# A change to a kernel

A Trainium2 kernel in Tile. Each change is traced through the code before it is run; then its result is given, and at the end why.

## The inputs

From the reference program:

~~~python
D_MODEL = 1024
BATCH = 1
SEQ = 512
DEPTH = 1
DEC_BATCH = 8
DEC_SEQ = 4
PAST_LEN = 4096
PAGE_SIZE = 128
PLE_DIM = 256
D_FF = 2816
EPS = 1e-6
SSD_HEADS = 16
SSD_HEADDIM = 64
SSD_DINNER = SSD_HEADS * SSD_HEADDIM
SSD_STATE = 128
SSD_GROUPS = 2
CONV_W = 4
SSD_CHUNK = 128
CONV_DIM = SSD_DINNER + 2 * SSD_GROUPS * SSD_STATE
HG_HEADS = 8
HG_DK = 128
HG_DV = 128
HG_WIDTH = HG_HEADS * HG_DV
HG_CHUNK = 16
D_MIX = SSD_DINNER + HG_WIDTH
D_IN_PROJ = SSD_DINNER + CONV_DIM + SSD_HEADS + 2 * HG_HEADS * HG_DK + 2 * HG_WIDTH
kernel_name = "hymba_ssd_hgrn2_macaron_step"
_drawn_inputs = setup_inputs
def setup_inputs(seed: int = 0) -> dict:
    key = jax.random.key(seed)
    ks = iter(jax.random.split(key, 40))
    f32 = jnp.float32
    nrm = lambda shape, s: jax.random.normal(next(ks), shape, f32) * s
    gain = lambda shape: 1.0 + nrm(shape, 0.02)
    dt0 = jnp.exp(jax.random.uniform(next(ks), (DEPTH, SSD_HEADS), f32, np.log(1e-3), np.log(1e-1)))
    return {
        "x_prompt": nrm((BATCH, SEQ, D_MODEL), 1.0),
        "x_sample": nrm((DEC_BATCH, DEC_SEQ, D_MODEL), 1.0),
        "state_conv": nrm((DEPTH, DEC_BATCH, CONV_W - 1, CONV_DIM), 1.0),
        "state_ssm": nrm((DEPTH, DEC_BATCH, SSD_HEADS, SSD_HEADDIM, SSD_STATE), 0.1),
        "state_hgrn": nrm((DEPTH, DEC_BATCH, HG_HEADS, HG_DK, HG_DV), 0.3),
        "p_prompt": nrm((DEPTH, BATCH, SEQ, PLE_DIM), 1.0),
        "p_sample": nrm((DEPTH, DEC_BATCH, DEC_SEQ, PLE_DIM), 1.0),
        "norm_ffn1": gain((DEPTH, D_MODEL)),
        "w_ffn1_up": nrm((DEPTH, D_MODEL, 2 * D_FF), D_MODEL ** -0.5),
        "w_ffn1_down": nrm((DEPTH, D_FF, D_MODEL), D_FF ** -0.5),
        "norm_mix": gain((DEPTH, D_MODEL)),
        "w_in": nrm((DEPTH, D_MODEL, D_IN_PROJ), D_MODEL ** -0.5),
        "conv_w": nrm((DEPTH, CONV_W, CONV_DIM), CONV_W ** -0.5),
        "conv_b": nrm((DEPTH, CONV_DIM), 0.02),
        "dt_bias": dt0 + jnp.log(-jnp.expm1(-dt0)),
        "a_log": jnp.log(jax.random.uniform(next(ks), (DEPTH, SSD_HEADS), f32, 1.0, 16.0)),
        "d_skip": gain((DEPTH, SSD_HEADS)),
        "ssd_norm": gain((DEPTH, SSD_DINNER)),
        "hg_lb_logits": nrm((DEPTH + 1, HG_HEADS * HG_DK), 0.1),
        "hg_norm": gain((DEPTH, HG_WIDTH)),
        "w_out": nrm((DEPTH, D_MIX, D_MODEL), D_MIX ** -0.5),
        "norm_ffn2": gain((DEPTH, D_MODEL)),
        "w_ffn2_up": nrm((DEPTH, D_MODEL, 2 * D_FF), D_MODEL ** -0.5),
        "w_ffn2_down": nrm((DEPTH, D_FF, D_MODEL), D_FF ** -0.5),
        "norm_ple": gain((DEPTH, D_MODEL)),
        "w_ple_gate": nrm((DEPTH, D_MODEL, D_MODEL), D_MODEL ** -0.5),
        "w_ple_proj": nrm((DEPTH, PLE_DIM, D_MODEL), PLE_DIM ** -0.5),
        "ple_post_norm": gain((DEPTH, D_MODEL)),
        "norm_final": gain((D_MODEL,)),
    }
def setup_inputs(seed=0):
    import zlib
    import numpy as np
    out = dict(_drawn_inputs(seed))
    spreads = {}
    factors = {'norm_ffn1': 4.821,
     'd_skip': 38.844,
     'ssd_norm': 28.65,
     'hg_norm': 46.838,
     'norm_ffn2': 8.0,
     'norm_ple': 64.0,
     'ple_post_norm': 64.0,
     'norm_final': 7.473}
    for name, (base, spread) in spreads.items():
        noise = np.random.default_rng([zlib.crc32(name.encode()), seed]).standard_normal(out[name].shape)
        drawn = base * np.exp(spread * noise) if base else spread * noise
        out[name] = __import__('jax').numpy.asarray(drawn.astype(out[name].dtype))
    for name, factor in factors.items():
        out[name] = (out[name] * factor).astype(out[name].dtype)
    return out
~~~

## The kernel

This version passes the check below. Parts that the changes do not touch are left out, as marked.

~~~python
from contextlib import ExitStack
import numpy as np
import concourse.bass as bass
import concourse.tile as tile
from concourse import mybir
from concourse._compat import with_exitstack
F32 = mybir.dt.float32
F32R = mybir.dt.float32r
BF16 = mybir.dt.bfloat16
AF = mybir.ActivationFunctionType
ALU = mybir.AluOpType
PSUM = bass.MemoryType.PSUM
DRAM = bass.MemoryType.DRAM
P = 128
T = 544
TP = 512
TS_ = 32
HN = 272
NB = 8
KD = 8
NFF = 22
NH = 8
EPS = 1e-6
NHB = 19
VEC = {}
# ... lines 26 to 31 left out
NVEC = _o
CST = {}
# ... lines 34 to 38 left out
NCST = _o
@with_exitstack
def body(ctx, tc, xT, pT, hconv, hssm, hhg, vecs, csts, w1u, w1d, w_in, w_dt, w_o, w2u, w2d, w_pg, w_pp,
         y_o, conv_o, ssmp_o, hgp_o, ssms_o, hgs_o):
    nc = tc.nc
    V, A, G, PE = nc.vector, nc.scalar, nc.gpsimd, nc.tensor
    def after(ins, prev):
        if prev is not None:
            tc.add_manual_dep(ins.ins, prev.ins.name,
                              mybir.DependencyInfo(mybir.DependencyClass.NoSync, mybir.DependencyReason.DATA),
                              reason="issue order")
    pinned, chain = [False], {}
    def pin(ins):
        if pinned[0]:
            after(ins, chain.get(ins.ins.engine))
            chain[ins.ins.engine] = ins
        return ins
    def tt(out, a, b, op, eng=None):
        pin((eng or V).tensor_tensor(out=out, in0=a, in1=b, op=op))
    def stt(out, a, s, b, op0, op1):
        pin(V.scalar_tensor_tensor(out=out, in0=a, scalar=s, in1=b, op0=op0, op1=op1))
    def ts(out, a, s1, op0, s2=None, op1=None, eng=None):
        if s2 is None:
            pin((eng or V).tensor_scalar(out=out, in0=a, scalar1=s1, scalar2=None, op0=op0))
        else:
            pin((eng or V).tensor_scalar(out=out, in0=a, scalar1=s1, scalar2=s2, op0=op0, op1=op1))
    def cp(out, a):
        pin(A.copy(out, a))
    def mm(out, w, x, **kw):
        pin(PE.matmul(out, w, x, **kw))
    tabled = [None, False]
    def act(out, in_, f, scale=1.0, bias=0.0, **kw):
        ins = pin(A.activation(out=out, in_=in_, func=f, scale=scale, bias=bias, **kw))
        if tabled[1] and f not in (AF.Copy, AF.Square):
            after(ins, tabled[0])
            tabled[0] = ins
    def f32(t):
        return t.bitcast(F32)
    const = ctx.enter_context(tc.tile_pool(name="const", bufs=1))
    xwp = ctx.enter_context(tc.tile_pool(name="xwp", bufs=1))
    wp = ctx.enter_context(tc.tile_pool(name="wp", bufs=3))
    dram = ctx.enter_context(tc.tile_pool(name="dram", bufs=1, space=DRAM))
    cst = const.tile([P, NCST], F32, name="cst")
    vec = const.tile([P, NVEC], F32, name="vec")
    ones = const.tile([P, P], F32, name="ones")
    epsc = const.tile([P, 1], F32, name="epsc")
    cdk = const.tile([P, 192], F32, name="cdk")
    dcs8 = const.tile([P, NH, 12], F32, name="dcs8")
# ... lines 87 to 89 left out
    G.memset(epsc, EPS)
    def vc(name, i):
        o = VEC[name][0] + i
        return vec[:, o:o + 1]
    def vs(name, a=0, b=None):
        o, w = VEC[name]
        return vec[:, o + a:o + (w if b is None else b)]
    def cs(name):
        o, w = CST[name]
        return cst[:, o:o + w]
    big = ctx.enter_context(tc.tile_pool(name="big", bufs=2, space=PSUM))
    sm = ctx.enter_context(tc.tile_pool(name="sm", bufs=4, space=PSUM))
    def small():
        return sm.tile([P, 512], F32, name="ps_s", tag="s")
    def slab(src, n=KD, parts=1):
        raw = wp.tile([P, 8, P], F32, name="wraw", tag="wraw", bufs=2)
        hi = wp.tile([P, 8, P], F32R, name="whi", tag="whi")
        lo = wp.tile([P, 8, P], F32R, name="wlo", tag="wlo")
        for i in range(parts):
            s = slice(i * n // parts, (i + 1) * n // parts)
            nc.sync.dma_start(raw[:, s], src[:, s])
            cp(hi[:, s], raw[:, s])
            tt(lo[:, s], raw[:, s], f32(hi[:, s]), ALU.subtract)
        return hi, lo
    def diag8(a):
        return bass.AP(tensor=a.tensor, offset=a.offset, ap=[a.ap[0], [40, 4], [1, 8]])
    BORD = (0, 2, 4, 6, 1, 3, 5, 7)
    def mm6(ps, whi, wlo, xhi, xlo, start, stop, m=P):
        seq = ((whi, xhi), (whi, xlo), (wlo, xhi))
        for n, (w, x) in enumerate(seq):
            for hf in range(2):
                mm(ps[:m, hf, :HN], w, x[:, hf * HN:(hf + 1) * HN], start=start and n == 0,
                          stop=stop and n == 2)
    def h2(t):
        return t.rearrange("p (a b) -> p a b", a=2)
    def new_xw(tag):
        return xwp.tile([P, T], F32R, name=tag, tag="xw", bufs=16)
    def split(src, scale):
        hi = new_xw("xwh")
        lo = new_xw("xwl")
        act(hi, src, AF.Copy, scale=scale)
        stt(lo, src, scale, f32(hi), ALU.mult, ALU.subtract)
        return hi, lo
    def inv_rms(out, srcs, n):
        for _ in inv_rms2(out, srcs, n):
            pass
    def inv_rms2(out, srcs, n, pss=None):
        pq = pss[0] if pss else small()
        offs = (0, P, 2 * P, 3 * P, T - P)
        for c, o in enumerate(offs):
            for i, src in enumerate(srcs):
                mm(pq[:, c:c + 1], src[:, o:o + P], ones[:, 0:1], start=i == 0, stop=i == len(srcs) - 1)
        ra = wp.tile([P, 8], F32, name="ra", tag="ra", bufs=2)
        act(ra[:, 0:5], pq[:, 0:5], AF.Sqrt, scale=1.0 / n, bias=epsc)
        pin(V.reciprocal(ra[:, 0:5], ra[:, 0:5]))
        yield
        pr, pt = pss[1:] if pss else (small(), small())
        for c in range(4):
            mm(pr[:, c * P:(c + 1) * P], ra[:, c:c + 1].to_broadcast([P, P]), cs("ident"), start=True, stop=True)
        mm(pt[:, :TS_], ra[:, 4:5].to_broadcast([P, P]), cs("ident")[:, P - TS_:], start=True, stop=True)
        cp(out[:, :TP], pr)
        cp(out[:, TP:], pt[:, :TS_])
    def rms_split(xs, nname):
        return [split(xs[k], vc(nname, k)) for k in range(KD)]
    def rms_two(xs, fp):
        accs = []
        for k in range(KD):
            sq = fp.tile([P, T], F32, name="sq", tag="h")
            act(sq, xs[k], AF.Square)
            if k in (0, 4):
                accs.append(sq)
            else:
                tt(accs[-1], accs[-1], sq, ALU.add, eng=G if k < 4 else V)
        return accs
    def rms_sq(xs, sqp, pool_adds=6, ring=False, tmp=None):
        acc = None
        for k in range(KD):
            if ring:
                sq = sqp.tile([P, T], F32, name="sq", tag="h")
            elif k:
                sq = (tmp or sqp).tile([P, T], F32, name="sq", tag="sq", bufs=2)
            else:
                sq = sqp.tile([P, T], F32, name="sq", tag="sqa", bufs=1)
            act(sq, xs[k], AF.Square)
            if acc is None:
                acc = sq
            else:
                tt(acc, acc, sq, ALU.add, eng=G if k < pool_adds else V)
        return acc
    def new_r():
        return xwp.tile([P, T], F32, name="r", tag="r", bufs=1)
    def rms_r(acc):
        r = new_r()
        inv_rms(r, acc, 1024)
        return r
    def product(ps, w, x, start):
        (hi, lo), o = w
        for n in range(3):
            for k in range(4):
                xh, xl = x[k // 2]
                mm(ps, (lo if n == 2 else hi)[:, o + k], (xl if n == 1 else xh)[:, k % 2],
                   start=start and k == 0 and n == 0, stop=k == 3 and n == 2, skip_group_check=not start)
    def ffn(xs, nname, wu, wd, fp, ht, acc=None, load=None, side=iter(())):
        pinned[0] = True
        chain.clear()
        X = {}
        taken = [0]
        def slot(nm, dt=F32):
            return ht(nm, dt).rearrange("p (a b) -> p a b", a=2)
        def cut(t, hi, lo):
            cp(hi, t)
            tt(lo, t, f32(hi), ALU.subtract)
            return hi, lo
        def put(key, i, t):
            if taken[0] < 8:
                hi = xwp.tile([P, 2, HN], F32R, name="bh", tag="xw", bufs=16)
                lo = xwp.tile([P, 2, HN], F32R, name="bl", tag="xw", bufs=16)
            else:
                hi, lo = [fp.tile([P, 2, HN], F32R, name="bx", tag="xw2", bufs=12) for _ in range(2)]
            taken[0] += 1
            X.setdefault(key, [None, None])[i] = cut(t, hi, lo)
        def wtile(pool, nm, n=8, **kw):
            return pool.tile([P, n, P], F32R, name=nm, tag=nm, **kw)
        def raw(nm, n, bufs):
            return fp.tile([P, n, P], F32, name=nm, tag=nm, bufs=bufs)
        W = {}
        def w_load(j):
            r1, r2 = raw("r1", 8, 1), raw("r2", 8, 1)
            r4 = wp.tile([P, 8, P], F32, name="wraw", tag="wraw", bufs=2)
            nc.sync.dma_start(r2[:, 0:4], wu[j][:, 8:12])
            nc.sync.dma_start(r4[:, 0:4], wu[j][:, 12:16])
            nc.sync.dma_start(r1, wu[j][:, 0:8])
            W[j] = {"r": (r1, r2, r4)}
        def w_s1(j):
            r1, r2, r4 = W[j]["r"]
            tt(r2[:, 4:8], r2[:, 0:4], r4[:, 0:4], ALU.add, eng=G)
        def w_c2(j):
            W[j][5] = cut(W[j]["r"][1][:, 4:8], wtile(fp, "w5h", 4, bufs=1), wtile(fp, "w5l", 4, bufs=1)), 0
        def w_s3(j):
            r1, r2, r4 = W[j]["r"]
            r3 = raw("r3", 8, 1)
            W[j]["r3"] = r3
            tt(r3.rearrange("p (a b) c -> p a (b c)", a=2), r2.rearrange("p (a b) c -> p a (b c)", a=2),
               r1[:, 0:4].rearrange("p b c -> p (b c)").unsqueeze(1).to_broadcast([P, 2, 512]), ALU.subtract)
        def w_s4(j):
            r1, r2, r4 = W[j]["r"]
            tt(r4[:, 4:8], r1[:, 4:8], W[j]["r3"][:, 4:8], ALU.subtract, eng=G)
        def w_c1(j):
            c = cut(W[j]["r"][0], wtile(wp, "whi"), wtile(wp, "wlo"))
            W[j][1], W[j][2] = (c, 0), (c, 4)
        def w_c3(j):
            c = cut(W[j]["r3"], wtile(fp, "w3h", bufs=1), wtile(fp, "w3l", bufs=1))
            W[j][7], W[j][6] = (c, 0), (c, 4)
        def w_c4(j):
            c = cut(W[j]["r"][2], wtile(wp, "whi"), wtile(wp, "wlo"))
            W[j][4], W[j][3] = (c, 0), (c, 4)
        hs = [None] * NFF
        rr = [None]
        def new_h(j):
            hs[j] = (ht("hh", F32R), ht("hl", F32R))
            return hs[j]
        blocks, plain, tq, accs = {}, [], [], []
        def block(kp, half):
            t = slot("b")
            for q in range(2):
                src, n = xs[2 * kp + q][:, half * HN:(half + 1) * HN], vc(nname, 2 * kp + q)
                if half:
                    act(t[:, q], src, AF.Copy, scale=n)
                else:
                    ts(t[:, q], src, n, ALU.mult)
            blocks[kp, half] = t
            return t
        def squares(kp):
            for k in (2 * kp, 2 * kp + 1):
                sq = ht("sq", F32)
                act(sq, xs[k], AF.Square)
                if k in (0, 4):
                    accs.append(sq)
                else:
                    tt(accs[-1], accs[-1], sq, ALU.add)
        def plain_mm(ps, kp, whi, wlo):
            xx = [X[1 if kp < 2 else 2][kp % 2], plain[kp] if kp < 2 else X[3][kp % 2]]
            for k in range(2):
                for q in range(2):
                    for n in range(3):
                        for hf in range(2):
                            mm(ps[q][hf], (wlo if n == 2 else whi)[q][:, 2 * kp + k], xx[hf][n == 1][:, k],
                               start=kp == 0 and k == 0 and n == 0, stop=kp == 3 and k == 1 and n == 2)
        def wide(nm):
            return fp.tile([P, T], F32, name=nm, tag=nm, bufs=1 if nm == "s12" else 2)
        def take(ps, *tags):
            out = []
            for q in range(2):
                t = wide(tags[q]) if tags[q] else ht("raw", F32)
                for hf in range(2):
                    cp(t[:, hf * HN:(hf + 1) * HN], ps[q][hf])
                out.append(t)
            return out
# ... lines 288 to 300 left out
        def two(nm):
            return [big.tile([P, 2, 512], F32, name=nm, tag="big") for _ in range(2)]
        def halves(t):
            return [[i[:, 0, :HN], i[:, 1, :HN]] for i in t]
        w0r = [wp.tile([P, 8, P], F32, name="wraw", tag="wraw", bufs=2) for _ in range(2)]
# ... lines 306 to 330 left out
        def combo(n, i):
            t[n, i] = slot("t")
            x, y = {1: (blocks[i, 1], blocks[i, 0]), 2: (blocks[2 + i, 1], t.get((1, i))),
                    3: (blocks[i, 1], blocks[2 + i, 1]), 4: (blocks[2 + i, 0], t.get((2, i)))}[n]
            tt(t[n, i], x, y, ALU.subtract)
# ... lines 336 to 340 left out
        w3r = [wp.tile([P, 8, P], F32, name="wraw", tag="wraw", bufs=2) for _ in range(2)]
# ... lines 342 to 378 left out
        pt = small()
# ... lines 380 to 382 left out
        w3h = [wtile(wp, "whi"), wtile(fp, "w3h", bufs=1)]
        w3l = [wtile(wp, "wlo"), wtile(fp, "w3l", bufs=1)]
# ... lines 385 to 418 left out
        def dn_prep():
            if todo and not ready:
                m, s0, n = todo.pop(0)
                rw = raw("dr", 4, 1)
                nc.sync.dma_start(rw[:, :n], wd[m, :, s0:s0 + n])
                hi, lo = wtile(fp, "dh", 4, bufs=2), wtile(fp, "dl", 4, bufs=2)
                cut(rw[:, :n], hi[:, :n], lo[:, :n])
                ready.append((m, s0, n, hi, lo))
        def dn_run():
            if ready:
                m, s0, n, hi, lo = ready.pop(0)
                ps = big.tile([P, 2, 512], F32, name="ps_dn", tag="big")
                for k in range(n):
                    mm6(ps, hi[:, k], lo[:, k], hs[s0 + k][0], hs[s0 + k][1], k == 0, k == n - 1)
                out.append((m, ps))
        def dn_out():
            while out:
                m, ps = out.pop(0)
                stt(h2(xs[m]), ps[:, :, :HN], 0.5, h2(xs[m]), ALU.mult, ALU.add)
# ... lines 438 to 440 left out
        def step(j, s):
            for i in steps.get((j, s), ()):
                next(early[i])
        def h_parts(j):
            g, s53 = st[j]["g"], st[j]["s53"]
            a = st[j]["a"]
            tt(g[:, HN:], g[:, HN:], s53[:, :HN], ALU.mult)
            tt(g[:, :HN], g[:, :HN], a[:, :HN], ALU.mult)
            cut(g, *new_h(j))
        def aside(j):
            if j > 4:
                next(side, None)
        def gate(o):
            act(o["g"], o["g"], AF.Silu)
            tt(o["g"], o["g"], rr[0], ALU.mult, eng=G)
        def period(j):
# ... lines 457 to 472 left out
            ed = big.tile([P, 2, 512], F32, name="ps_ed", tag="big")
# ... lines 474 to 494 left out
            if j - 2 in GROUPS:
                todo.extend((m, j - 5, 4) for m in range(KD))
            product(ed[:, 0, :HN], w[2], X[2], True)
            cp(v["s12"][:, HN:], a[:, :HN])
            if nxt:
                w_s3(nxt)
# ... lines 501 to 515 left out
            v["g"] = g
            tt(h2(g), h2(v["s12"]), ed[:, :, :HN], ALU.add)
            tt(g, g, rr[0], ALU.mult)
            dn_run()
        GROUPS = {3: 4, 7: 4, 11: 4, 15: 4, NFF - 1: 6}
# ... lines 521 to 523 left out
        def last_slab(m):
            hi, lo = slab(wd[m, :, s0:NFF], n)
            ps = big.tile([P, 2, 512], F32, name="ps_dn", tag="big")
            return ps, hi, lo
# ... lines 528 to 531 left out
        def part(t, ks):
            ps, hi, lo = t
            for k in ks:
                mm6(ps, hi[:, k], lo[:, k], hs[s0 + k][0], hs[s0 + k][1], k == 0, k == n - 1)
        ts_ = tail
        aside(NFF)
        part(ts_[0], range(n - 1))
        gate(o)
        cp(o["s53"][:, HN:], o["a"][:, :HN])
        tt(o["s53"][:, :HN], o["s53"][:, :HN], o["s53"][:, HN:], ALU.add, eng=G)
        tail.append(last_slab(1))
        product(o["a"][:, :HN], W[NFF - 1][4], X[4], False)
# ... lines 544 to 546 left out
        aside(NFF)
        for _ in side:
            pass
        pinned[0] = False
        for m in range(KD):
            t = ts_[m] if m < 2 else last_slab(m)
            part(t, range(n - 1, n) if m < 2 else range(n))
            stt(h2(xs[m]), t[0][:, :, :HN], 0.5, h2(xs[m]), ALU.mult, ALU.add)
    x_sp = dram.tile([KD, P, T], F32, name="x_sp")
    acs_d = dram.tile([5, 16, P], F32, name="acs_d")
    bk_d = dram.tile([2, TS_, P], F32, name="bk_d")
    xst_d = dram.tile([2, TS_, 512], F32, name="xst_d")
    vst_d = dram.tile([NH, TS_, 2 * P], F32, name="vst_d")
    with tc.tile_pool(name="f1", bufs=NHB, reuse_waits="tile") as fp:
        xs = []
        for k in range(KD):
            xs.append(fp.tile([P, T], F32, name=f"x{k}", bufs=1))
        def load_x(kp):
            for k in (2 * kp, 2 * kp + 1):
                nc.sync.dma_start(xs[k], xT[k])
            if kp == 3:
                nc.sync.dma_start(cst, csts)
        def hring(nm, dt):
            return fp.tile([P, T], dt, name=nm, tag="h")
        ffn(xs, "n_f1", w1u, w1d, fp, hring, load=load_x)
        for k in range(KD):
            nc.scalar.dma_start(x_sp[k], xs[k])
        xw = rms_split(xs, "n_mix")
        r = rms_r(rms_two(xs, fp))
    def hs2(fp, nm, dt=F32):
        return fp.tile([P, 512], dt, name=nm, tag="u", bufs=6)
    def ssm_updates(fp, ht, tmp):
        for g in range(2):
            xde = ht("xde", F32)[:, :512]
            bk = ht("bk", F32R)
            bkf, Bh = f32(bk[:, :P]), bk[:, P:2 * P]
            for i in range(4):
                nc.sync.dma_start(xde[32 * i:32 * i + 32], xst_d[g])
                nc.sync.dma_start(bkf[32 * i:32 * i + 32], bk_d[g])
            yield
            yield
            yield
            xst = tmp()
            Bk = fp.tile([P, P], F32, name="Bks", tag="Bks", bufs=1)
            cp(Bh, bkf)
            cp(xst, xde)
            cp(Bk, f32(Bh))
            tt(xst[64:], xde[64:], f32(xst[64:]), ALU.subtract)
            for i in (32, 96):
                tt(Bk[i:i + 32], bkf[i:i + 32], f32(Bh[i:i + 32]), ALU.subtract)
            yield
            for b in range(NB):
                h0 = ht("h0", F32)[:, :512]
                nc.sync.dma_start(h0, hssm[g, b])
                yield
                h3 = h0.rearrange("p (h q) -> p h q", q=64)
                o = 64 + 16 * b + 8 * g
                tt(h3, h3, cdk[:, o:o + 8].unsqueeze(2).to_broadcast([P, 8, 64]), ALU.mult)
                Bm = fp.tile([P, P], F32R, name="Bm", tag="Bm", bufs=1)
                ts(Bm, Bk, cs("bmask")[:, b:b + 1], ALU.mult)
                yield
                pu = small()
                mm(pu, Bm, xst, start=True, stop=True)
                yield
                tt(h0, h0, pu, ALU.add)
                nc.sync.dma_start(ssms_o[g, b], h0)
                yield
    def hg_update(xp, h, hf, st):
        if hf == 0:
# ... lines 616 to 618 left out
            vst = xp.tile([P, 2, P], F32R, name="vst", tag="vst", bufs=2)
            A.copy(vst, vsf)
            for i in (32, 96):
                tt(vst[i:i + 32, 0], vsf[i:i + 32, 0], f32(vst[i:i + 32, 0]), ALU.subtract)
# ... lines 623 to 638 left out
    with tc.tile_pool(name="ma", bufs=20, reuse_waits="tile") as ap:
        def ring(nm, dt=F32):
            return ap.tile([P, T], dt, name=nm, tag="a")
        def proj(src):
            hi, lo = slab(src)
            ps = big.tile([P, 2, 512], F32, name="ps_in", tag="big")
            for k in range(KD):
                mm6(ps, hi[:, k], lo[:, k], xw[k][0], xw[k][1], k == 0, k == KD - 1)
            return ps
        cT = [ring(f"cT{m}") for m in range(12)]
        with ExitStack() as mix:
            dp = mix.enter_context(tc.tile_pool(name="dtp", bufs=1, reuse_waits="tile"))
            cvs = ExitStack()
            sp = cvs.enter_context(tc.tile_pool(name="cv", bufs=1, reuse_waits="tile"))
            hist = sp.tile([P, 12, 24], F32, name="hist")
            nc.scalar.dma_start(hist, hconv)
            ncv = sp.tile([P, 12, 27], F32, name="ncv")
            SO = 3 + TP
            dt_ = dp.tile([P, 80], F32, name="dt_")
            acs = dp.tile([P, 80], F32, name="acs")
            din = dp.tile([P, 80], F32, name="din")
            dend = dp.tile([P, 80], F32, name="dend")
            da = dp.tile([P, 80], F32, name="da")
            def dt_chain():
                draw = sp.tile([P, KD, 16], F32, name="draw")
                dhl = sp.tile([P, KD, 32], F32R, name="dhl")
# ... lines 665 to 667 left out
                ps = big.tile([P, 2, 512], F32, name="ps_dt", tag="big")
# ... lines 669 to 673 left out
                dtf = sp.tile([32, T], F32, name="dtf")
# ... lines 675 to 680 left out
                dx = sp.tile([P, 80], F32, name="dx")
# ... lines 682 to 688 left out
                d1 = sp.tile([P, 80], F32, name="d1")
                d2 = sp.tile([P, 80], F32, name="d2")
                dq = sp.tile([P, 80], F32, name="dq")
# ... lines 692 to 703 left out
                av = sp.tile([P, 80], F32, name="av")
# ... lines 705 to 713 left out
                dam = sp.tile([TS_, NB, 16], F32, name="dam")
# ... lines 715 to 727 left out
                acr = sp.tile([16, T], F32, name="acr")
# ... lines 729 to 733 left out
            for m in range(12):
# ... lines 735 to 737 left out
                cin = sp.tile([P, SO + 7 * NB], F32, name="cin", bufs=2)
# ... lines 739 to 747 left out
                L = SO + 7 * NB - 3
                ca = sp.tile([P, SO + 7 * NB], F32, name="ca", bufs=2)
# ... lines 750 to 757 left out
            sp = mix.enter_context(tc.tile_pool(name="ssd", bufs=1, reuse_waits="tile"))
            hp = mix.enter_context(tc.tile_pool(name="hg", bufs=1, reuse_waits="tile"))
            St = [sp.tile([P, 8, 64], F32, name=f"S{g}") for g in range(2)]
            def bc3(t, o, n, w, rows=P):
                return t[:rows, o:o + n].unsqueeze(2).to_broadcast([rows, n, w])
            def ssd_chunk(c, g):
# ... lines 764 to 770 left out
                E = sp.tile([P, 8, P], F32, name="E", bufs=1)
# ... lines 772 to 778 left out
                cb = sp.tile([P, P], F32, name="cb", bufs=1)
# ... lines 780 to 784 left out
                xdt = sp.tile([P, 8, 64], F32, name="xdt", bufs=1)
                xde = sp.tile([P, 8, 64], F32, name="xde", bufs=1)
# ... lines 787 to 790 left out
                Bk = sp.tile([P, P], F32, name="Bk", bufs=1)
# ... lines 792 to 795 left out
                if smpl:
                    Cm = sp.tile([P, NB, TS_], F32, name="Cm", bufs=1)
# ... lines 798 to 802 left out
                    for b in BORD:
                        j = b // 2
                        h0 = sp.tile([P, 512], F32, name="h0", bufs=4)
# ... lines 806 to 808 left out
                else:
                    pst = small()
                    PE.matmul(pst, Bk, xef, start=True, stop=True)
                    S_ = St[g]
# ... lines 813 to 822 left out
                if pi is not None:
                    yk = sp.tile([P, 8, 64], F32, name="yk", bufs=1)
# ... lines 825 to 838 left out
            lb = hp.tile([P, 8], F32, name="lb")
            omlb = hp.tile([P, 8], F32, name="omlb")
            lt = hp.tile([P, 8], F32, name="lt")
# ... lines 842 to 850 left out
            smask = hp.tile([P, 2, T], BF16, name="smask")
# ... lines 852 to 855 left out
            def ev(h, i, nm):
                ps = proj(w_in[20 + 4 * h + i])
                t = hp.tile([P, T], F32, name=nm, tag=nm, bufs=1)
                tt(h2(t), ps[:, :, :HN], h2(r), ALU.mult)
                return t
            def zv(m, nm):
                ps = proj(w_in[12 + m])
                t = hp.tile([P, T], F32, name=nm, tag=nm, bufs=1)
                tt(h2(t), ps[:, :, :HN], h2(r), ALU.mult)
                return t
            def sg(x, eng):
                t = hp.tile([P, T], F32, name="sg", bufs=2)
                act(t, x, AF.Sigmoid)
                tt(x, x, t, ALU.mult, eng=eng)
            def gates(h, f, q):
                ts(f, f, omlb[:, h:h + 1], ALU.mult, lb[:, h:h + 1], ALU.add)
                lf = hp.tile([P, T], F32, name="lf", bufs=1)
                act(lf, f, AF.Ln)
                ts(f, f, -1.0, ALU.mult, 1.0, ALU.add)
                cw = hp.tile([P, T], F32, name="cw", bufs=2)
                bb = hp.tile([P, T], F32, name="bb", bufs=2)
                V.tensor_tensor_scan(cw, smask[:, 0], lf, 0.0, op0=ALU.mult, op1=ALU.add)
                V.tensor_tensor_scan(bb, smask[:, 1], lf, 0.0, op0=ALU.mult, op1=ALU.add)
                mid = hp.tile([P, 16], F32, name="mid", bufs=2)
                V.tensor_copy(mid, cw[:, 15:TP:32])
                bm = hp.tile([P, 4, 4], F32, name="bm", bufs=2)
                V.tensor_copy(bm.rearrange("p a b -> p (a b)"), bb[:, 15:TP:32])
                ends = hp.tile([P, 12], F32, name="ends", bufs=2)
# ... lines 884 to 887 left out
                e1 = hp.tile([P, T], F32, name="e1", bufs=2)
                act(e1, cw, AF.Exp)
                act(cw, cw, AF.Exp, scale=-1.0)
                e2 = hp.tile([P, T], F32, name="e2", bufs=2)
# ... lines 892 to 900 left out
                pw = hp.tile([P, 4, 3, 4], F32, name="pw", bufs=2)
# ... lines 902 to 911 left out
            def attend(h, v, e1, e2, cw, bb, pw):
                vk = hp.tile([P, 4, P], F32, name="vk", bufs=1)
                kk = hp.tile([P, 4, P], F32, name="kk", bufs=1)
# ... lines 915 to 924 left out
                for j in range(3):
                    qp = hp.tile([P, 4, 4, 32], F32, name=f"qp{j}", bufs=1)
# ... lines 927 to 931 left out
                vst = hp.tile([TS_, 2, P], F32, name="vst", bufs=1)
# ... lines 933 to 939 left out
                at = hp.tile([P, 4, P], F32, name="att", bufs=1)
                tt(at, pat.rearrange("p (c t) -> p c t", t=P), cs("triu").unsqueeze(1).to_broadcast([P, 4, P]), ALU.mult)
                return vk, kk, vst, at
            def outs(h, vk, kk, vst, at, e1, e2, cw):
# ... lines 944 to 946 left out
                S = None
                for c in range(4):
# ... lines 949 to 953 left out
                    Sn = hp.tile([P, P], F32, name="S", bufs=2)
# ... lines 955 to 958 left out
                    S = Sn
                nc.sync.dma_start(hgp_o[h], S)
                ss = hp.tile([P, 8], F32, name="ss", bufs=2)
                G.memset(ss, 1.0)
                on = hp.tile([P, 5, P], F32, name="on", bufs=1)
                for c in range(4):
                    act(on[:, c], po[:, c * P:(c + 1) * P], AF.Square, accum_out=ss[:, c:c + 1])
                s0 = hp.tile([P, NB, P], F32, name="s0", bufs=1)
# ... lines 967 to 969 left out
                qm = hp.tile([P, NB, TS_], F32, name="qm", bufs=1)
                tt(qm, e1[:, TP:].unsqueeze(1).to_broadcast([P, NB, TS_]),
                   cs("bcol").rearrange("p (a b) -> p a b", b=TS_), ALU.mult)
                ass = hp.tile([TS_, TS_], F32, name="ass", bufs=2)
# ... lines 974 to 1000 left out
            def unit():
                if next(units[0], 1) is not None:
                    units.pop(0)
# ... lines 1004 to 1052 left out
        xp2 = ctx.enter_context(tc.tile_pool(name="x2", bufs=1, side="right", reuse_waits="tile"))
        with tc.tile_pool(name="mx", bufs=1, reuse_waits="tile") as xp:
            mo = []
            for k in range(8):
                hi = xp.tile([P, T], F32R, name="ohh", tag="ohl", bufs=16)
                lo = xp.tile([P, T], F32R, name="ohl", tag="ohl", bufs=16)
                A.copy(hi, o_hg[k])
                tt(lo, o_hg[k], f32(hi), ALU.subtract)
                mo.append((hi, lo))
            for g in range(2):
                sqs = []
                for q in range(4):
                    m = 4 * g + q
                    if m > 5:
                        ps = proj(w_in[12 + m])
                        z = xp.tile([P, T], F32, name="z", bufs=2)
                        tt(h2(z), ps[:, :, :HN], h2(r), ALU.mult)
                        act(z, z, AF.Silu)
                        tt(cT[m], cT[m], z, ALU.mult)
                    sq = xp.tile([P, T], F32, name="ysq", tag="ysq", bufs=2)
                    act(sq, cT[m], AF.Square)
                    if q:
                        tt(sqs[0], sqs[0], sq, ALU.add, eng=G if q < 3 else V)
                    else:
                        sqs.append(sq)
                rg = xp.tile([P, T], F32, name="rg", bufs=1)
                inv_rms(rg, sqs, 512)
                for q in range(4):
                    m = 4 * g + q
                    tt(cT[m], cT[m], rg, ALU.mult)
                    mo.append(split(cT[m], vc("ssd_norm", m)))
            xb = xp2.tile([P, KD, T], F32, name="xb")
            xs = [xb[:, k] for k in range(KD)]
            for k in range(KD):
                nc.sync.dma_start(xs[k], x_sp[k])
            st, begun = {}, []
            ups = []
            for b in range(NB):
                for g in range(2):
                    ups.append(lambda h=b, hf=g: hg_update(xp, h, hf, st))
            halves = [(m, h) for q in range(4) for h in ((0, 1) if q < 2 else (1, 0)) for m in (2 * q, 2 * q + 1)]
            pss = {}
            for i, (m, h) in enumerate(halves):
                first = m not in pss
                if first:
                    pss[m] = big.tile([P, 2, 512], F32, name="ps_wo", tag="big")
                hi, lo = slab(w_o[m, :, 8 - 8 * h:16 - 8 * h])
                for k in range(8):
                    mm6(pss[m], hi[:, k], lo[:, k], *mo[8 * h + k], first and k == 0, not first and k == 7)
                for g in begun:
                    next(g, None)
# ... lines 1104 to 1106 left out
                for g in begun:
                    next(g)
                if not first:
                    tt(h2(xs[m]), pss[m][:, :, :HN], h2(xs[m]), ALU.add)
            for g in begun:
                next(g, None)
            acc2 = rms_sq(xs, xp2, 6, tmp=xp)
        with tc.tile_pool(name="f2", bufs=1, reuse_waits="tile") as fp:
            ffn(xs, "n_f2", w2u, w2d, fp, ring, acc2, side=ssm_updates(
                fp, ring, lambda: xp2.tile([P, 512], F32R, name="xst", tag="sqa", bufs=1)))
    with tc.tile_pool(name="f3", bufs=34, reuse_waits="tile") as fp:
        def hslot(nm, dt=F32):
            return fp.tile([P, T], dt, name=nm, tag="h")
        def eslot(nm, dt=F32):
            return fp.tile([P, T], dt, name=nm, tag="e", bufs=12)
        ph, es = [], []
        wpp = [slab(w_pp[i]) for i in range(2)]
        for k in range(2):
            t = eslot("pt")
            nc.sync.dma_start(t, pT[k])
            hi, lo = eslot("pth", F32R), eslot("ptl", F32R)
            A.copy(hi, t)
            tt(lo, t, f32(hi), ALU.subtract)
            ph.append((hi, lo))
        for m in range(KD):
            hi, lo = wpp[m // 4]
            ps = big.tile([P, 2, 512], F32, name="ps_e", tag="big")
            for k in range(2):
                i = 2 * (m % 4) + k
                mm6(ps, hi[:, i], lo[:, i], ph[k][0], ph[k][1], k == 0, k == 1)
            e = eslot("e")
            A.copy(h2(e), ps[:, :, :HN])
            es.append(e)
        xw = rms_split(xs, "n_ple")
        acc_x = rms_two(xs, fp)
        eacc = fp.tile([P, T], F32, name="eacc", bufs=1)
        def e_scale():
            ea = rms_two(es, fp)
            yield
            inv_rms(eacc, ea, 1024)
            for m in range(KD):
                stt(es[m], es[m], vc("ple_post", m), eacc, ALU.mult, ALU.mult)
            yield
        eg = e_scale()
        wg = []
        def gslab(m):
            hi = [hslot("gh", F32R) for _ in range(2)]
            lo = [hslot("gl", F32R) for _ in range(2)]
            raw = wp.tile([P, 8, P], F32, name="wraw", tag="wraw", bufs=2)
            nc.sync.dma_start(raw, w_pg[m])
            for i in range(2):
                rv = raw[:, 4 * i:4 * i + 4].rearrange("p a b -> p (a b)")
                A.copy(hi[i][:, :512], rv)
                tt(lo[i][:, :512], rv, f32(hi[i][:, :512]), ALU.subtract)
            wg.append((hi, lo))
        gslab(0)
        gslab(1)
        def final(hf, acc, sq):
            sl = slice(hf * HN, (hf + 1) * HN)
            cks = [0, P, HN - P]
            pf = big.tile([P, 2, 512], F32, name="ps_f", tag="big")
            pq, pr = pf[:, 0], pf[:, 1]
            for c, o in enumerate(cks):
                PE.matmul(pq[:, c:c + 1], acc[:, o:o + P], ones[:, 0:1], start=True, stop=True)
            ra = fp.tile([P, 8], F32, name="ra", bufs=2)
            V.tensor_copy(ra[:, 0:3], pq[:, 0:3])
            for c, o in enumerate(cks):
                PE.matmul(pq[:, 4 + c:5 + c], sq[:, o:o + P], ones[:, 0:1], start=True, stop=True)
            tt(ra[:, 0:3], ra[:, 0:3], pq[:, 4:7], ALU.add)
            act(ra[:, 0:3], ra[:, 0:3], AF.Sqrt, scale=1.0 / 1024, bias=epsc)
            V.reciprocal(ra[:, 0:3], ra[:, 0:3])
            yield
            for c, o in enumerate(cks):
                a = 2 * P - o if c == 2 else 0
                PE.matmul(pr[:, o + a:o + P], ra[:, c:c + 1].to_broadcast([P, P]), cs("ident")[:, a:], start=True,
                          stop=True)
            rs = hslot("rs")[:, :HN]
            A.copy(rs, pr[:, :HN])
            parts = ((0, 2, V), (2, 4, V), (4, 6, V), (6, 8, G))
            for a, b, eng in parts:
                rr = (rs if eng is G else pr[:, :HN]).unsqueeze(1).to_broadcast([P, b - a, HN])
                tt(xb[:, a:b, sl], xb[:, a:b, sl], rr, ALU.mult, eng=eng)
            for a, b, eng in parts:
                nc.sync.dma_start(y_o[a:b, :, sl].rearrange("m p t -> p m t"), xb[:, a:b, sl])
            yield
        xqa = xp2.tile([P, T], F32, name="xqa", tag="sqa", bufs=1)
        fin = iter(())
        for hf in range(2):
            sl = slice(hf * HN, (hf + 1) * HN)
            acc = None
            pend = []
            for m in range(KD):
                if hf == 0 and m >= 2:
                    gslab(m)
                hi, lo = wg[m]
                if hf == 0 and m in (0, 2):
                    pg = big.tile([P, 2, 512], F32, name="ps_pg", tag="big")
                ps = pg[:, m % 2] if hf == 0 and m < 4 else small()
                for k in range(KD):
                    for n, (w, x) in enumerate(((hi, 0), (hi, 1), (lo, 0))):
                        PE.matmul(ps[:, :HN], w[k // 4][:, k % 4 * P:k % 4 * P + P], xw[k][x][:, sl],
                                  start=k == 0 and n == 0, stop=k == KD - 1 and n == 2)
                if hf == 0 and m == 1:
                    r = rms_r(acc_x)
                if hf == 0 and m in (2, 4):
                    next(eg)
                if hf == 1 and m in (1, 2):
                    next(fin)
                pend.append((m, ps))
                if hf == 0 and m < 4:
                    continue
                for i, ps in pend:
                    t = fp.tile([P, HN], F32, name="gt", tag="ft", bufs=4)
                    tt(t, ps[:, :HN], r[:, sl], ALU.mult)
                    act(t, t, AF.Sigmoid)
                    if hf == 1 and i == KD - 1:
                        tc.keep_in_program_order(A.preload_act_table(AF.Sqrt))
                    tt(t, t, es[i][:, sl], ALU.mult)
                    tt(xs[i][:, sl], xs[i][:, sl], t, ALU.add)
                    sq = xqa[:, sl] if i == 0 else fp.tile([P, HN], F32, name="xq", tag="xq", bufs=2)
                    act(sq, xs[i][:, sl], AF.Square)
                    act(xs[i][:, sl], xs[i][:, sl], AF.Copy, scale=vc("n_fin", i))
                    if acc is None:
                        acc = sq
                    elif i < KD - 1:
                        tt(acc, acc, sq, ALU.add)
                pend = []
            fin = final(hf, acc, sq)
        for _ in fin:
            pass
_INS = ["xT", "pT", "hconv", "hssm", "hhg", "vecs", "csts", "w1u", "w1d", "w_in", "w_dt", "w_o", "w2u",
        "w2d", "w_pg", "w_pp"]
_OUTS = [("y", (KD, P, T)), ("conv", (P, 12, 27)), ("ssmp", (2, P, 512)), ("hgp", (NH, P, P)),
         ("ssms", (2, NB, P, 512)), ("hgs", (NH, P, NB, P))]
def _shape_constants():
    s = np.arange(P)
    out = np.zeros((P, NCST), np.float32)
    def put(name, a):
        o, w = CST[name]
        out[:a.shape[0], o:o + w] = a
# ... lines 1247 to 1251 left out
    put("btri", np.tile(same & (q[:, None] <= q[None, :]), (1, 4)))
    put("bstril", np.tile(same & (q[:, None] > q[None, :]), (1, 4)))
# ... lines 1254 to 1257 left out
def _tiles(w, order=None):
    k, m = w.shape
    return w.reshape(k // P, P, m // P, P).transpose(2, 1, 0, 3)
def _layout(i):
    a = {n: np.asarray(v) for n, v in i.items()}
    x = np.concatenate([a["x_prompt"][0], a["x_sample"].reshape(TS_, 1024)], 0)
    p = np.concatenate([a["p_prompt"][0, 0], a["p_sample"][0].reshape(TS_, 256)], 0)
    d = {"xT": x.T.reshape(KD, P, T), "pT": p.T.reshape(2, P, T)}
    d["hconv"] = a["state_conv"][0].transpose(2, 0, 1).reshape(12, P, 24).transpose(1, 0, 2)
    d["hssm"] = a["state_ssm"][0].reshape(NB, 2, 8, 64, P).transpose(1, 0, 4, 2, 3).reshape(2, NB, P, 512)
    d["hhg"] = a["state_hgrn"][0].transpose(1, 2, 0, 3)
    col = lambda v: np.asarray(v).reshape(-1, P).T
    rep = lambda v: np.broadcast_to(np.tile(np.asarray(v).reshape(16), 5)[None], (P, 80))
    parts = {"n_f1": col(a["norm_ffn1"]), "n_mix": col(a["norm_mix"]),
             "conv_w": a["conv_w"][0].reshape(4, 12, P).transpose(2, 0, 1).reshape(P, 48), "conv_b": col(a["conv_b"]),
             "d_skip": col(np.repeat(a["d_skip"][0], 64)), "ssd_norm": col(a["ssd_norm"]), "hg_norm": col(a["hg_norm"]),
             "lb0": col(a["hg_lb_logits"][0]), "lb1": col(a["hg_lb_logits"][1]), "n_f2": col(a["norm_ffn2"]),
             "n_ple": col(a["norm_ple"]), "ple_post": col(a["ple_post_norm"]), "n_fin": col(a["norm_final"]),
             "dtb": rep(a["dt_bias"]), "alog": rep(a["a_log"])}
    d["vecs"] = np.concatenate([parts[n] for n in VEC], 1)
    d["csts"] = _shape_constants()
    def up(w):
        t = _tiles(w)
        g, u = t[:NFF], t[NFF:]
        return np.concatenate([g, u], 2)
    d["w1u"], d["w2u"] = up(a["w_ffn1_up"][0]), up(a["w_ffn2_up"][0])
    d["w1d"], d["w2d"] = _tiles(a["w_ffn1_down"][0]), _tiles(a["w_ffn2_down"][0])
    w = a["w_in"][0]
    z, xbc, dtw, q, f, v, og = np.split(w, [1024, 2560, 2576, 3600, 4624, 5648], axis=1)
    hd = np.stack([_tiles(t) for t in (q, f, v, og)], 1).reshape(32, P, KD, P)
    d["w_in"] = np.concatenate([_tiles(xbc), _tiles(z), hd], 0)
    d["w_dt"] = dtw.reshape(KD, P, 16).transpose(1, 0, 2)
    d["w_o"] = _tiles(a["w_out"][0])
    d["w_pg"] = _tiles(a["w_ple_gate"][0])
    pp = _tiles(a["w_ple_proj"][0])
    d["w_pp"] = pp.reshape(2, 4, P, 2, P).transpose(0, 2, 1, 3, 4).reshape(2, P, 8, P)
    return d
def kernel(**inputs):
    import concourse.bacc as _bacc
    import concourse.tile as _tile
    from concourse.bass_utils import run_bass_kernel_spmd as _run
    lay = _layout(inputs)
    nc = _bacc.Bacc("TRN2", target_bir_lowering=False, num_devices=1)
    arrays, args = {}, []
    for name in _INS:
        arr = np.ascontiguousarray(lay[name])
        arrays[f"in_{name}"] = arr
        args.append(nc.dram_tensor(f"in_{name}", arr.shape, mybir.dt.from_np(arr.dtype), kind="ExternalInput").ap())
    for name, shape in _OUTS:
        args.append(nc.dram_tensor(f"out_{name}", shape, F32, kind="ExternalOutput").ap())
# ... lines 1308 to 1322 left out
~~~

## The check

Each version is built for the chip and then run in the instruction-level simulator with its race detector on. The run must end, and the outputs must be finite and agree with the reference within bounds. A version can fail by a data race, a semaphore race, a deadlock, NaN or inf, wrong values, a read of memory that it has not written, or a refusal by the build. The simulator fills memory that was never written with NaN and refuses most reads of bytes that still belong to an earlier tile. Tile gives a tile its slot at its first write; tiles of one tag take their slots in the order in which the code first writes them, while other ready work may be reordered; a deadlock over slots is found when the kernel is built.

## Change 1, to the kernel above

~~~diff
--- before.py
+++ after.py
@@ -189,7 +189,7 @@
                 xh, xl = x[k // 2]
                 mm(ps, (lo if n == 2 else hi)[:, o + k], (xl if n == 1 else xh)[:, k % 2],
                    start=start and k == 0 and n == 0, stop=k == 3 and n == 2, skip_group_check=not start)
-    def ffn(xs, nname, wu, wd, fp, ht, acc=None, load=None, side=iter(())):
+    def ffn(xs, nname, wu, wd, fp, ht, acc=None, load=None, side=iter(()), done_m=None):
         pinned[0] = True
         chain.clear()
         X = {}
@@ -552,6 +552,8 @@
             t = ts_[m] if m < 2 else last_slab(m)
             part(t, range(n - 1, n) if m < 2 else range(n))
             stt(h2(xs[m]), t[0][:, :, :HN], 0.5, h2(xs[m]), ALU.mult, ALU.add)
+            if done_m:
+                done_m(m)
     x_sp = dram.tile([KD, P, T], F32, name="x_sp")
     acs_d = dram.tile([5, 16, P], F32, name="acs_d")
     bk_d = dram.tile([2, TS_, P], F32, name="bk_d")
@@ -1111,56 +1113,83 @@
             for g in begun:
                 next(g, None)
             acc2 = rms_sq(xs, xp2, 6, tmp=xp)
-        with tc.tile_pool(name="f2", bufs=1, reuse_waits="tile") as fp:
-            ffn(xs, "n_f2", w2u, w2d, fp, ring, acc2, side=ssm_updates(
-                fp, ring, lambda: xp2.tile([P, 512], F32R, name="xst", tag="sqa", bufs=1)))
-    with tc.tile_pool(name="f3", bufs=34, reuse_waits="tile") as fp:
-        def hslot(nm, dt=F32):
-            return fp.tile([P, T], dt, name=nm, tag="h")
-        def eslot(nm, dt=F32):
-            return fp.tile([P, T], dt, name=nm, tag="e", bufs=12)
-        ph, es = [], []
-        wpp = [slab(w_pp[i]) for i in range(2)]
-        for k in range(2):
-            t = eslot("pt")
-            nc.sync.dma_start(t, pT[k])
-            hi, lo = eslot("pth", F32R), eslot("ptl", F32R)
-            A.copy(hi, t)
-            tt(lo, t, f32(hi), ALU.subtract)
-            ph.append((hi, lo))
-        for m in range(KD):
-            hi, lo = wpp[m // 4]
-            ps = big.tile([P, 2, 512], F32, name="ps_e", tag="big")
+        fp = ctx.enter_context(tc.tile_pool(name="f2", bufs=1, reuse_waits="tile"))
+        def et(nm, dt=F32):
+            return fp.tile([P, T], dt, name=nm, tag="bx", bufs=12)
+        def ft(tag, nm, bufs, dt=F32):
+            return fp.tile([P, T], dt, name=nm, tag=tag, bufs=bufs)
+        ph, es, xw, ea, wpp = [], [], [], {}, []
+        def square(key, src, tags, home):
+            if key not in ea:
+                ea[key] = home()
+                act(ea[key], src, AF.Square)
+            else:
+                sq = ft(*tags)
+                act(sq, src, AF.Square)
+                tt(ea[key], ea[key], sq, ALU.add)
+        def e_load():
             for k in range(2):
-                i = 2 * (m % 4) + k
-                mm6(ps, hi[:, i], lo[:, i], ph[k][0], ph[k][1], k == 0, k == 1)
-            e = eslot("e")
-            A.copy(h2(e), ps[:, :, :HN])
-            es.append(e)
-        xw = rms_split(xs, "n_ple")
-        acc_x = rms_two(xs, fp)
-        eacc = fp.tile([P, T], F32, name="eacc", bufs=1)
+                t = ring("pt")
+                nc.sync.dma_start(t, pT[k])
+                hi, lo = et("pth", F32R), et("ptl", F32R)
+                A.copy(hi, t)
+                tt(lo, t, f32(hi), ALU.subtract)
+                ph.append((hi, lo))
+        def e_part(ms):
+            for m in ms:
+                hi, lo = wpp[m // 4]
+                ps = big.tile([P, 2, 512], F32, name="ps_e", tag="big")
+                for k in range(2):
+                    i = 2 * (m % 4) + k
+                    mm6(ps, hi[:, i], lo[:, i], ph[k][0], ph[k][1], k == 0, k == 1)
+                e = et("e")
+                A.copy(h2(e), ps[:, :, :HN])
+                es.append(e)
+                square("e", e, ("s53", "esq", 2), lambda: ft("s12", "ea", 1))
+        def after_m(m):
+            xw.append(split(xs[m], vc("n_ple", m)))
+            square("x", xs[m], ("g", "sq", 2), lambda: xp2.tile([P, T], F32, name="sqa", tag="sqa", bufs=1))
+            if m == 2:
+                e_load()
+                wpp.append(slab(w_pp[0]))
+            elif m == 3:
+                e_part(range(4))
+            elif m == 5:
+                wpp.append(slab(w_pp[1]))
+                gslab(0)
+            elif m == 6:
+                e_part((4, 5))
+                gslab(1)
+            elif m == 7:
+                e_part((6, 7))
         def e_scale():
-            ea = rms_two(es, fp)
             yield
-            inv_rms(eacc, ea, 1024)
+            eacc = ft("g", "eacc", 2)
+            inv_rms(eacc, [ea["e"]], 1024)
             for m in range(KD):
                 stt(es[m], es[m], vc("ple_post", m), eacc, ALU.mult, ALU.mult)
             yield
-        eg = e_scale()
         wg = []
         def gslab(m):
-            hi = [hslot("gh", F32R) for _ in range(2)]
-            lo = [hslot("gl", F32R) for _ in range(2)]
+            if m in (0, 4, 5, 6, 7):
+                hi, lo = ([ring(n, F32R)[:, :512] for _ in range(2)] for n in ("gh", "gl"))
+            else:
+                f = lambda n, w: fp.tile([P, w, P], F32R, name="gw", tag=n, bufs=1).rearrange("p a b -> p (a b)")
+                if m == 3:
+                    hi, lo = f("r3", 8), (f("w5h", 4), f("w5l", 4))
+                else:
+                    hi, lo = [f(n, 8) for n in (("w3h", "w3l") if m == 1 else ("r1", "r2"))]
+                hi, lo = [t if isinstance(t, tuple) else (t[:, :512], t[:, 512:]) for t in (hi, lo)]
             raw = wp.tile([P, 8, P], F32, name="wraw", tag="wraw", bufs=2)
             nc.sync.dma_start(raw, w_pg[m])
             for i in range(2):
                 rv = raw[:, 4 * i:4 * i + 4].rearrange("p a b -> p (a b)")
-                A.copy(hi[i][:, :512], rv)
-                tt(lo[i][:, :512], rv, f32(hi[i][:, :512]), ALU.subtract)
+                A.copy(hi[i], rv)
+                tt(lo[i], rv, f32(hi[i]), ALU.subtract)
             wg.append((hi, lo))
-        gslab(0)
-        gslab(1)
+        ffn(xs, "n_f2", w2u, w2d, fp, ring, acc2, side=ssm_updates(
+            fp, ring, lambda: xp2.tile([P, 512], F32R, name="xst", tag="sqa", bufs=1)), done_m=after_m)
+        eg = e_scale()
         def final(hf, acc, sq):
             sl = slice(hf * HN, (hf + 1) * HN)
             cks = [0, P, HN - P]
@@ -1168,7 +1197,7 @@
             pq, pr = pf[:, 0], pf[:, 1]
             for c, o in enumerate(cks):
                 PE.matmul(pq[:, c:c + 1], acc[:, o:o + P], ones[:, 0:1], start=True, stop=True)
-            ra = fp.tile([P, 8], F32, name="ra", bufs=2)
+            ra = wp.tile([P, 8], F32, name="ra", tag="ra", bufs=2)
             V.tensor_copy(ra[:, 0:3], pq[:, 0:3])
             for c, o in enumerate(cks):
                 PE.matmul(pq[:, 4 + c:5 + c], sq[:, o:o + P], ones[:, 0:1], start=True, stop=True)
@@ -1180,7 +1209,7 @@
                 a = 2 * P - o if c == 2 else 0
                 PE.matmul(pr[:, o + a:o + P], ra[:, c:c + 1].to_broadcast([P, P]), cs("ident")[:, a:], start=True,
                           stop=True)
-            rs = hslot("rs")[:, :HN]
+            rs = ft("g", "rs", 2)[:, :HN]
             A.copy(rs, pr[:, :HN])
             parts = ((0, 2, V), (2, 4, V), (4, 6, V), (6, 8, G))
             for a, b, eng in parts:
@@ -1207,7 +1236,7 @@
                         PE.matmul(ps[:, :HN], w[k // 4][:, k % 4 * P:k % 4 * P + P], xw[k][x][:, sl],
                                   start=k == 0 and n == 0, stop=k == KD - 1 and n == 2)
                 if hf == 0 and m == 1:
-                    r = rms_r(acc_x)
+                    r = rms_r([ea["x"]])
                 if hf == 0 and m in (2, 4):
                     next(eg)
                 if hf == 1 and m in (1, 2):
@@ -1216,14 +1245,14 @@
                 if hf == 0 and m < 4:
                     continue
                 for i, ps in pend:
-                    t = fp.tile([P, HN], F32, name="gt", tag="ft", bufs=4)
+                    t = fp.tile([P, 4, P], F32, name="gt", tag=("dh", "dl")[i % 2], bufs=2).rearrange("p a b -> p (a b)")[:, :HN]
                     tt(t, ps[:, :HN], r[:, sl], ALU.mult)
                     act(t, t, AF.Sigmoid)
                     if hf == 1 and i == KD - 1:
                         tc.keep_in_program_order(A.preload_act_table(AF.Sqrt))
                     tt(t, t, es[i][:, sl], ALU.mult)
                     tt(xs[i][:, sl], xs[i][:, sl], t, ALU.add)
-                    sq = xqa[:, sl] if i == 0 else fp.tile([P, HN], F32, name="xq", tag="xq", bufs=2)
+                    sq = xqa[:, sl] if i == 0 else ft("s53", "xq", 2)[:, :HN]
                     act(sq, xs[i][:, sl], AF.Square)
                     act(xs[i][:, sl], xs[i][:, sl], AF.Copy, scale=vc("n_fin", i))
                     if acc is None:
~~~

### Trace

1. The diff, in order.
   - `ffn` gains `done_m=None`; after each of the eight closing `stt` writes to `xs[m]` it calls `done_m(m)`.
   - The `with` pool `f2` becomes `ctx.enter_context(...)`, opened inside the `ma` block. Pool `f3` is removed, and everything after it now runs inside `ma`.
   - New helpers: `et` (tag `"bx"`, 12 buffers of `[P, T]`), `ft` (named tags), `square`, `e_load`, `e_part`, `after_m`.
   - `gslab` moves from `f3` tag `h` to ring `a`, or to tags `r1`, `r2`, `r3`, `w3h`, `w3l`, `w5h`, `w5l`.
   - `e_scale` uses `ea["e"]`, with `eacc` in tag `g`. `ra` goes to `wp`, `rs` to `g`, `gt` to `dh`/`dl`, `xq` to `s53`, and `rms_r` takes `[ea["x"]]`.

2. Are names bound before use? `after_m` calls `gslab` at m = 5 and appends to `wg`. Both are defined above the `ffn(...)` call, and so are `xw`, `wpp`, `ph` and `es`. `eg = e_scale()` follows `ffn`. The first `next(eg)` reaches the bare `yield`; the second computes `eacc`, after `e_part((6, 7))` has filled `es` and `ea["e"]`. Closed by the order of those lines.

3. Slab rotation in `wp`, three `whi` slots. m = 2 uses its own slab, then `slab(w_pp[0])` is taken; m = 3 takes `last_slab(3)`, runs `part`, then `e_part(range(4))` reads `wpp[0]`. Only two newer tiles exist at most, so its slot is not required back before the read. At m = 5 `slab(w_pp[1])` is taken, then slabs 6 and 7; `e_part((4, 5))` follows slab 6. The tile after slab 7 would be the third newer one, and none is taken before `e_part((6, 7))`. No cycle.

4. Ring `a`, 20 slots. `gslab` 0, 4, 5, 6 and 7 each take four tiles: 20. Are the earlier holders gone? At m = 5 only `gslab(0)` takes four, while the last group of six `hh`/`hl` pairs holds 12, and the two `pt` tiles are read by their copies and subtractions. By `gslab(4)`, after `ffn`, the last `part` has been issued, so nothing keeps those twelve. `gslab(7)` brings the ring to exactly 20 and no later ring request appears. Closed.

5. Single-buffer tags for `gslab` 1, 2, 3. m = 1: `w3h`, `w3l` are `[P, 8, P]`, split into `[:, :512]` and `[:, 512:]`. m = 2: `r1`, `r2`, eight planes each. m = 3: `r3` for hi and the pair `w5h`, `w5l`, four planes each, for lo. Each half is 512 columns, which matches the matmul slice `k % 4 * P`. Those buffers' FFN readers precede the `done_m` loop in the code. Shapes and reuse agree.

6. The `sqa` slot of `xp2`: `xst` from `ssm_updates` is finished because `for _ in side: pass` precedes the final loop. `ea["x"]` then takes it. `xqa` is first written at `hf == 0`, m = 4, through `sq = xqa[:, sl]`, while `r = rms_r([ea["x"]])` is issued at m = 1. The slot is free by then.

7. Is `et`'s tag an existing buffer? The FFN has `fp.tile([P, 2, HN], F32R, name="bx", tag="xw2", bufs=12)`: "bx" there is a name, and the tag is `xw2`. `et` asks for `tag="bx", bufs=12`. Slots are shared by tag, so this is a second set of twelve in `f2`. Its users are `pth`/`ptl` (2 × 2 = 4) plus eight `e` tiles, exactly 12. One tile is 544 × 4 = 2176 B, so twelve are 26,112 B per partition. The old `f3` held such tiles after `f2` and `ma` had closed; now they sit beside both.

8. Does it fit? Bytes per partition while `f2` is open:
   - `xwp`: 16 × 2176 + 2176 (`r`) = 36,992.
   - `wp`: `wraw` 2 × 4096, `whi` and `wlo` 3 × 4096 each, `ra` 64: 32,832.
   - `ma`: 20 × 2176 = 43,520.
   - `x2`: `xb` 17,408 + `sqa` 2176 = 19,584.
   - `f2`, old tags: `r1`, `r2`, `r3` 12,288; `w5h`, `w5l` 4096; `w3h`, `w3l` 8192; `xw2` 26,112; `s12` 2176; `s53` and `g` 8704; `dr` 2048; `dh`, `dl` 8192; `Bks`, `Bm` 1024. Sum 72,832.
   - `const`, before padding: `ones` 512, `cdk` 768, `dcs8` 384, `epsc` 4 = 1668. `vec` is 308 columns by the `parts` list, 1232. `cst` is partly unseen; `ident` 128, `triu` 128, `bmask` 8 and `bcol` 256 columns alone give 2080.
   
   The sum without `bx` is 36,992 + 32,832 + 43,520 + 19,584 + 72,832 + 4980 = 210,740 B. The Trainium skill's SBUF page gives 224 KiB active per partition on trn2, about 208 KiB (212,992 B) after the descriptor scratch. The passing kernel therefore fits with at most 2252 B to spare before the unseen `cst` columns.

9. With `bx`: 210,740 + 26,112 = 236,852 B. That exceeds 212,992 by 23,860 B, and exceeds even the full 224 KiB (229,376 B) by 7476 B. Could other removals offset it? The removed `f3` tiles were never alive with `f2`. The reused tags (`g`, `s53`, `s12`, `dh`, `dl`) keep their widths: `gt` is `[P, 4, P]` = 2048 B, as the tiles of `dh` and `dl` were before, `esq` 2176 B, as those of `s53` were. `mx`, `mix` and its pools are closed before `f2` opens and are not in the sum. Nothing shrinks. The sum stands as an overflow.

10. Pool order: `f2` is opened above `ma` but closed by `ctx` after it. `x2`, which also outlives `ma`, was opened with `side="right"`; `f2` has no side. Whether the builder refuses that release order is not settled by the printed lines, and the verdict does not need it.

11. Remaining places. `final`'s `ra` uses the same `wp` tag, shape and buffer count as `inv_rms2`. `gt` slices `[:, :HN]`, 272 of 512 columns. `rs` as an SBUF copy keeps GpSimd off PSUM. The result copies in `e_part` run on ScalarE from PSUM into SBUF, which is legal. No second fault appears in these places.

12. Weighing: slot rotation, ring count and tile contents close. The separate `"bx"` tag adds 26,112 B to a partition with at most 2252 B left, certain on every schedule and met while pools are laid out at build, before any instruction runs. The forecast is a build refusal for lack of SBUF space.

Verdict before the run: the build refuses it (chance of passing: 5 in 100).

### Result

The version was refused by the build.

~~~text
ValueError: Not enough space for pool "f2" with 96.625 kb per partition, max_allocated=0 in MemoryType.SB. There was 71.5 kb per partition left
  Pool allocated at kernel.py:1116
  line 1338, in kernel: body(tc, *args)
~~~

## Trying a fix

Steps 7 to 9 found it: 72,832 + 26,112 = 98,944 B is the message's 96.625 kb against 71.5 left. The repair must have `et` share the dead `xw2` slots, same width and count; `side="right"`, as `x2` has, settles step 10's release order.

~~~diff
--- before.py
+++ after.py
@@ -1114,7 +1114,7 @@
                 next(g, None)
             acc2 = rms_sq(xs, xp2, 6, tmp=xp)
-        fp = ctx.enter_context(tc.tile_pool(name="f2", bufs=1, reuse_waits="tile"))
+        fp = ctx.enter_context(tc.tile_pool(name="f2", bufs=1, side="right", reuse_waits="tile"))
         def et(nm, dt=F32):
-            return fp.tile([P, T], dt, name=nm, tag="bx", bufs=12)
+            return fp.tile([P, T], dt, name=nm, tag="xw2", bufs=12)
         def ft(tag, nm, bufs, dt=F32):
             return fp.tile([P, T], dt, name=nm, tag=tag, bufs=bufs)
~~~

`f2` falls to 71.125 kb, under 71.5. The twelve `et` tiles now wait for readers of `X`, all issued before the `done_m` loop, so no wait runs backwards. On the right, `f2` closes before `x2` and `ma` closes alone on the left. The remaining risk is a slot cycle in ring `a` at m = 5, where 12 + 2 + 4 = 18 of 20 slots suffice, or one resting on lines left out. Chance of passing: 83 in 100.

The patched version passed the check.

The run confirms that the patched pool fits and that sharing the slots gives no deadlock or wrong value; the patched version was not run on a chip. The patch cures the fault for the check, giving up only a separate set of slots. "The repair must have `et` share" is too strong: freeing 25,728 B elsewhere in the pool would also fit.

## Why change 1 failed

Within a pool Tile shares slots by tag, and the name of a tile that is given a tag shares nothing; this pool rule, with the space that the build reports, decides the case. Before the change the "pt", "pth", "ptl" and "e" tiles lay in `f3`, opened only after `f2` and `ma` had closed, so they could use the space those pools had held.

On a chip. The build refuses this version, so no program exists and nothing reaches a chip.

The trace in hindsight. Steps 7 to 9 decided it. The 23,860 B overflow in step 9 was a total without the unseen `cst` columns; the message gives 25,728 B, and the 2252 B margin of step 8 was really 384 B, within its stated bound. Some of the `f2` tags may also be used in left-out lines of `period`, but the exact match bears out their total. Step 10's doubt stays open: the build stopped on space, and the patched version opens `f2` on the right, so no run shows whether closing it after `ma` on the left is refused. The slot claims of steps 3 to 6 were not reached in the refused build; the patched version keeps those lines and passes.

To carry over. When tiles move into a pool that stays open beside others, compare each new tile's tag, not the name beside it, with the pool's existing tags. Add any new tag's buffers times bytes, and any growth of an existing tag's width or buffer count, to the pool's total, and compare that total with the space that the other open pools leave.
